# A change to a kernel

A Trainium2 kernel in raw Bass. Each change is traced through the code before it is run; then its result is given, and at the end why.

## The inputs

From the reference program:

~~~python
D_MODEL = 2048
BATCH = 1
SEQ = 512
DEPTH = 1
DEC_BATCH = 8
DEC_SEQ = 4
PAST_LEN = 4096
PAGE_SIZE = 128
N_META = 16
H_A = 4
DH_A = 128
D_A = H_A * DH_A
H_IDX = 16
D_IDX = 64
TOPK_MAX = 256
N_BUCKETS = 32
MAX_DIST = 128
Q_BLOCK = 128
H_B = 12
P_B = 64
D_B = H_B * P_B
N_B = 128
G_B = 2
CONV_W = 4
CONV_B = D_B + 2 * G_B * N_B
H_C = 6
DK_C = 128
DV_C = 128
D_C = H_C * DV_C
CONV_C = 2 * H_C * DK_C + H_C * DV_C
D_MIX = D_A + D_B + D_C
D_FF = 4 * D_MODEL
CHUNK = 64
EPS = 1e-6
ATTN_SCALE = DH_A ** -0.5
IDX_SCALE = (H_IDX * D_IDX) ** -0.5
SPLIT_SIZES = (D_A, D_A, D_A, H_IDX * D_IDX, D_IDX, H_IDX, D_B, CONV_B, H_B, CONV_C, D_C, H_C, H_C)
N_IN = sum(SPLIT_SIZES)
kernel_name = "hybrid_dsa_ssd_gdn_decode_step"
~~~

The reference program's inputs, by name, type and shape:

~~~text
x_prompt: float32 [1, 512, 2048]
x_sample: float32 [8, 4, 2048]
cache_k: float32 [1, 320, 128, 4, 128]
cache_v: float32 [1, 320, 128, 4, 128]
cache_kidx: float32 [1, 320, 128, 64]
page_table: int32 [8, 32]
state_ssm_conv: float32 [1, 8, 3, 1280]
state_ssm: float32 [1, 8, 12, 64, 128]
state_gdn_conv: float32 [1, 8, 3, 2304]
state_gdn: float32 [1, 8, 6, 128, 128]
meta_tokens: float32 [16, 2048]
rel_bias: float32 [32, 4]
norm_mix: float32 [1, 2048]
w_in: float32 [1, 2048, 7784]
q_norm: float32 [1, 128]
k_norm: float32 [1, 128]
ssm_conv_w: float32 [1, 4, 1280]
ssm_conv_b: float32 [1, 1280]
ssm_dt_bias: float32 [1, 12]
ssm_A_log: float32 [1, 12]
ssm_D: float32 [1, 12]
ssm_norm: float32 [1, 768]
gdn_conv_w: float32 [1, 4, 2304]
gdn_dt_bias: float32 [1, 6]
gdn_A_log: float32 [1, 6]
gdn_norm: float32 [1, 128]
w_out: float32 [1, 2048, 2048]
norm_mlp: float32 [1, 2048]
w_up: float32 [1, 2048, 8192]
w_down: float32 [1, 8192, 2048]
~~~

## The kernel

This version passes the check below. Parts that the changes do not touch are left out, as marked.

~~~python
from collections import namedtuple
from contextlib import ExitStack
import numpy as np
import concourse.bass as bass
from concourse import mybir
F32 = mybir.dt.float32
U32 = mybir.dt.uint32
I32 = mybir.dt.int32
ALU = mybir.AluOpType
ACT = mybir.ActivationFunctionType
AX = mybir.AxisListType
AP = bass.AP
P = 128
D = 2048
KT = D // P
SEQ, META = 512, 16
TP = SEQ + META
DB, DT = 8, 4
TS = DB * DT
TOK = TP + TS
HALF = TOK // 2
NT = [128, 128, 128, 128, TOK - 512]
TAIL = NT[4]
TAILP = TP - 512
HA, DH = 4, 128
DA = HA * DH
HI, DI = 16, 64
HB, PB, NB = 12, 64, 128
DBm = HB * PB
HC, DK = 6, 128
DC = HC * DK
CB = DBm + 4 * NB
CC = 3 * DC
NCONV = (CB + CC) // P
PAST, PAGE, PAGES = 4096, 128, 32
TOPP, TOPS = 128, 256
# ... lines 37 to 123 left out
class LoadAndNorm:
    def __init__(self, nc, dram, sb):
        self.nc, self.dram, self.sb = nc, dram, sb
    def enter(self, ctx, stage, ps):
        sem = lambda n: ctx.enter_context(self.nc.semaphore(f"ln_{n}"))
        sbuf = lambda n, s: ctx.enter_context(self.nc.sbuf_tensor(f"ln_{n}", s, F32))
# ... lines 130 to 152 left out
    def store_x(self, sp):
        sp.wait_ge(self.evac, 20)
        sp.dma_start(self.dram["xT"], self.xT[:, :, :].rearrange("p k t -> p (k t)")).then_inc(self.saved, 16)
    def tensor(self, pe):
        ident = self.sb["ident"]
        pe.wait_ge(self.sb["const_in"], 16 * self.sb["n_const"])
        for i in range(5):
            pe.wait_ge(self.x_in[i], 16 * len(tile_rows(i)))
            for g in range(4):
# ... lines 162 to 168 left out
                last.then_inc(self.turned, 1)
# ... lines 170 to 178 left out
    def squares(self, act):
        h, sb = self.sb["h"], self.sb
# ... lines 181 to 190 left out
    def roots_out(self, act):
        act.wait_ge(self.spread, 1)
        act.activation(self.rstd[:, 0:512], self.rstd_ps[0][:, :], ACT.Copy)
        act.activation(self.rstd[:, 512:TOK], self.rstd_ps[1][:, 0:TAIL], ACT.Copy).then_inc(self.rstd_ready, 1)
# ... lines 195 to 197 left out
    def turn_out(self, dve):
        for i in range(5):
            for g in range(4):
                n = 4 * i + g
                dve.wait_ge(self.turned, n + 1)
# ... lines 203 to 233 left out
XW = RAW + DB * 7
YW = XW - 3
FETCHED, DIRECT = tuple(range(10, 17)), tuple(range(19, 27))
AHEAD = FETCHED + DIRECT
class ConvAhead:
    def __init__(self, nc, dram, sb, first_load):
        self.nc, self.dram, self.sb, self.at = nc, dram, sb, first_load + DIRECT[0]
    def enter(self, ctx, stored, staged):
        sem = lambda n: ctx.enter_context(self.nc.semaphore(f"ca_{n}"))
        sbuf = lambda n, s: ctx.enter_context(self.nc.sbuf_tensor(f"ca_{n}", s, F32))
# ... lines 244 to 247 left out
        self.par = old[:, 3 * XW:3 * XW + 5 * len(AHEAD)].rearrange("p (f w) -> p f w", w=5)
        self.y, self.state = sbuf("y", [P, 2, YW]), sbuf("state", [P, len(AHEAD), DB, 3])
        self.par_in, self.zeroed, self.laid, self.tapped, self.conv, self.silu, self.chain = (
            sem(n) for n in ("par_in", "zeroed", "laid", "tapped", "conv", "silu", "chain"))
# ... lines 252 to 263 left out
    def sync(self, sp, n):
        if n == TOKEN_LOADS:
            for group, at in ((FETCHED, 0), (DIRECT, len(FETCHED))):
                to, of = slice(at, at + len(group)), slice(group[0], group[-1] + 1)
                sp.dma_start(self.par[:, to, :], self.dram["conv_par"][:, of, :]).then_inc(self.par_in, 16)
# ... lines 269 to 290 left out
    def first_tap(self, act, job, evac, evicted):
# ... lines 292 to 302 left out
        act.activation(own[:, :, 3:7], new, ACT.Copy).then_inc(self.laid, 1)
        act.wait_ge(self.laid, j + 1)
# ... lines 305 to 308 left out
    def taps(self, dve, job):
# ... lines 310 to 312 left out
        for i in range(1, 4):
            ins = dve.scalar_tensor_tensor(out=y, in0=x[:, i:i + YW], scalar=self.par[:, a, i:i + 1], in1=y,
                                           op0=ALU.mult, op1=ALU.add)
            if i < 3:
                ins.then_inc(self.chain, 1)
                dve.wait_ge(self.chain, 2 * j + i)
        ins.then_inc(self.conv, 1)
    def finish(self, act, job):
# ... lines 321 to 323 left out
        act.wait_ge(self.conv, j + 1)
# ... lines 325 to 332 left out
    def saved(self, act):
# ... lines 334 to 337 left out
def project_in(nc, dram, sb, plan, tag, banks, side=None, front=None, ahead=None):
# ... lines 339 to 341 left out
    with ExitStack() as ctx:
        sem = lambda n: ctx.enter_context(nc.semaphore(f"{tag}_{n}"))
        stage = ctx.enter_context(nc.sbuf_tensor(f"{tag}_stage", [P, 4, CH], F32))
        ps = [ctx.enter_context(nc.psum_tensor(f"{tag}_ps{n}", [P, CH], F32)) for n in range(banks)]
# ... lines 346 to 356 left out
        first_out = [sum(outputs(ld) for ld in loads[:n]) for n in range(N + 1)]
        staged_until = [sum(outputs(ld) for m, ld in enumerate(loads[:n]) if strip(m) is None) for n in range(N + 1)]
# ... lines 359 to 364 left out
        def bank_free(pe, b):
# ... lines 366 to 368 left out
            elif b - feature_out >= banks:
                pe.wait_ge(evac, b - banks + 1)
            elif feature_out:
                pe.wait_ge(evac, feature_out)
        steps_until = lambda n: sum(outputs(ld) == 0 for ld in loads[:n + 1])
        arrived = lambda n: 16 * sum(len(ld.segs) for ld in loads[:n + 1])
# ... lines 375 to 394 left out
        def _(sp):
            if front:
                front.sync(sp)
            for n, ld in enumerate(loads):
                half = ld.kn // PARTS
                for q in range(PARTS):
# ... lines 401 to 403 left out
                    for col, width in ld.segs:
                        k0 = ld.k0 + half * q
                        src = dram["w_in"][0, P * k0:P * (k0 + half), col:col + width]
# ... lines 407 to 415 left out
            if front:
                sp.wait_ge(front.saved, 16)
        @block.tensor
        def _(pe):
            if front:
                front.tensor(pe)
            for n, ld in enumerate(loads):
# ... lines 423 to 429 left out
                if ld.kind == "F":
                    for k in range(KT):
                        wait_for_split(k)
                        for a, x in ((0, 0), (0, 1), (1, 0)):
                            for y in range(2):
                                first, last = k == 0 and a == x == 0, k == KT - 1 and a == 1
                                if first:
                                    bank_free(pe, b + y)
                                ins = pe.matmul(bank_of(b + y)[:, 0:HALF], piece(a, k), f32r(h[:, x, k, two_halves(y)]),
                                                start=first, stop=last)
                                if last:
                                    ins.then_inc(product, 1)
                        if side and k == KT // 2 - 1:
                            side.tensor(pe, 2 * n)
                else:
                    for m in range(5):
                        tok = slice(P * m, P * (m + 1)) if m < 4 else slice(TOK - P, TOK)
                        for k in range(4):
# ... lines 448 to 451 left out
                            for a, x in ((0, 0), (1, 0), (0, 1)):
                                first, last = ld.step == k == a == x == 0, ld.step == 3 and k == 3 and x == 1
                                if first:
                                    bank_free(pe, b + m)
                                ins = pe.matmul(bank_of(b + m)[:, 0:w], f32r(h[:, x, ld.k0 + k, tok]), piece(a, k),
                                                start=first, stop=last)
                        if ld.step == 3:
                            ins.then_inc(product, 1)
                        elif m == 4:
                            ins.then_inc(stepped, 1)
# ... lines 462 to 464 left out
        def _(act):
# ... lines 466 to 471 left out
            if front:
                front.squares(act)
# ... lines 474 to 482 left out
            for n, ld in enumerate(loads):
                for x in range(outputs(ld)):
# ... lines 485 to 492 left out
                    else:
                        rows, cols = slice(0 if x < 4 else 64, P), ld.width
                        kept = slice(0 if x < 4 else P - TAIL, P)
# ... lines 496 to 514 left out
            if ahead:
                ahead.saved(act)
        @block.vector
        def _(dve):
# ... lines 519 to 536 left out
            if side:
                side.saved(dve)
# ... lines 539 to 554 left out
class Chain:
    def __init__(self, eng, sem):
        self.eng, self.sem, self.n = eng, sem, 0
    def __call__(self, ins):
        self.n += 1
        ins.then_inc(self.sem, 1)
        self.eng.wait_ge(self.sem, self.n)
# ... lines 562 to 581 stand in the diff
        par_in, zeroed = sem("conv_par_in"), sem("conv_zeroed")
# ... lines 583 to 590 stand in the diff
        before = lambda at: sum(f in nth for f in strips[0:at])
        own_before = lambda at: sum(f not in AHEAD for f in strips[0:at])
        brought = lambda at: strips[at] in AHEAD
        def dest(at):
            if brought(at):
                return done_ahead[:, AHEAD.index(strips[at]), :]
# ... lines 597 to 608 stand in the diff
        g_par_in, cleared, raw_in, g_chain, exp_u, ln_w, exp_b, rate_ready, g_ready, sums, cums, done = (
            sem(f"g_{n}") for n in ("par_in", "cleared", "raw_in", "chain", "exp_u", "ln_w", "exp_b", "rate_ready",
                                    "g_ready", "sums", "cums", "done"))
        za, wr, sq_ready, summed, root = (sem(f"g_{n}") for n in ("za", "wr", "sq_ready", "summed", "root"))
        g, dt, beta = sb["g"], sb["dt"], sb["beta"]
        block = ctx.enter_context(nc.Block())
        @block.sync
        def _(sp):
            def gate_inputs():
                for dst, name, at, n in ((bias, "ssm_dt_bias", 0, 12), (bias, "gdn_dt_bias", 12, 6),
# ... lines 619 to 629 left out
            for k, f in enumerate(own_at):
                if k >= RX:
                    sp.wait_ge(conv, k - RX + 1)
                sp.dma_start(xp[:, k % RX, 3:RAW], dram["projT"][R_CONV + P * strips[f]:R_CONV + P * (strips[f] + 1), :]
                             ).then_inc(x_in[k % RX], 16)
                if k == 0:
                    sp.dma_start(state[:, :, :, :], dram["conv_state"]).then_inc(par_in, 16)
                    sp.dma_start(par[:, :, :], dram["conv_par"]).then_inc(par_in, 16)
                if k == 2:
                    gate_inputs()
                if k in (1, 3):
                    half = slice(AHEAD_HALF * (k > 1), min(len(AHEAD), AHEAD_HALF * (1 + (k > 1))))
                    sp.dma_start(done_ahead[:, half, :], dram["convT"][:, half, :]).then_inc(ahead_in[k > 1], 16)
# ... lines 643 to 654 stand in the diff
            pool.memset(xp[:, :, 0:3], 0.0).then_inc(zeroed, 1)
            pool.wait_ge(par_in, 32)
            pool.wait_ge(zeroed, 1)
            for k, f in enumerate(own_at):
                x, own = xp[:, k % RX], xp[:, k % RX, RAW:XW].rearrange("p (b c) -> p b c", c=7)
                new = x[:, 3 + TP:RAW].rearrange("p (b c) -> p b c", c=DT)
# ... lines 661 to 671 stand in the diff
                k = own_before(f)
                if f in fed and fed.index(f) >= R:
                    act.wait_ge(turned, before(fed[fed.index(f) - R] + 1))
                act.wait_ge(conv, k + 1)
                act.activation(dest(f)[:, 0:TP], y[:, k % RY, 0:TP], ACT.Silu)
                own = y[:, k % RY, RAW:RAW + DB * 7 - 3]
                src = AP(tensor=own.tensor, offset=own.offset, ap=[list(own.ap[0]), [7, DB], [1, DT]])
                act.activation(dest(f)[:, TP:TOK].rearrange("p (b t) -> p b t", t=DT), src, ACT.Silu
                               ).then_inc(act_ready, 1)
            def tokens_out(f):
                n, turn = nth[strips[f]], before(f)
                act.wait_ge(turned, turn + 1)
                act.activation(sb["tm"][:, 0:4, n * P:(n + 1) * P], big[turn % 2][:, :, :], ACT.Copy)
                act.activation(sb["tm"][0:TAIL, 4, n * P:(n + 1) * P], small[turn % 2][0:TAIL, :], ACT.Copy
                               ).then_inc(small_out, 1)
            def gate_steps(f):
                if f == AT_GATES + 1:
# ... lines 689 to 691 left out
                    act.activation(u[:, :, :], w[:, :, :], ACT.Exp, scale=-1.0).then_inc(exp_u, 1)
                    act.activation(beta[:, :, :], raw[:, :, 18:24], ACT.Exp, scale=-1.0).then_inc(exp_b, 1)
                if f == AT_GATES + 3:
                    act.wait_ge(wr, 1)
                    act.activation(lw[:, :, :], w[:, :, :], ACT.Ln).then_inc(ln_w, 1)
                if f == AT_GATES + 8:
                    act.wait_ge(done, 1)
                    act.activation(sb["el"][:, :, :], pe_ps[:, :, :], ACT.Exp)
                    act.activation(sb["ecum"][:, :, :], sb["cum"][:, :, 0:18], ACT.Exp)
                    act.activation(sb["wend"][:, :, :], sb["wend"][:, :, :], ACT.Exp)
# ... lines 702 to 724 stand in the diff
            act.activation(rn[:, :, :], rn[:, :, :], ACT.Sqrt, bias=sb["eps"][:, 0:1]).then_inc(root, 1)
# ... lines 726 to 735 stand in the diff
                    step(dve.memset(rn[:, :, :], 1.0))
                    dve.wait_ge(g_par_in, 128)
                    dve.wait_ge(raw_in, 160)
                    step(dve.memset(sb["cum"][:, :, :], 0.0))
                    step(dve.tensor_tensor(z[:, :, :], raw[:, :, 0:18], bc(bias[:, :].unsqueeze(1), [P, 5, 18]), ALU.add))
                    dve.scalar_tensor_tensor(out=w[:, :, :], in0=z[:, :, :], scalar=-1.0, in1=z[:, :, :], op0=ALU.mult,
                                             op1=ALU.max).then_inc(za, 1)
                if f == AT_GATES + 2:
# ... lines 744 to 750 left out
                if f == AT_GATES + 4:
# ... lines 752 to 761 left out
                    for b in range(9):
                        ins = dve.tensor_scalar(by_block[0:TAIL, b, :], g[0:TAIL, 4, :], sb["members"][0:TAIL, b:b + 1], None,
                                                ALU.mult)
                    ins.then_inc(g_ready, 1)
# ... lines 766 to 768 left out
                if f == AT_GATES + 7:
                    dve.wait_ge(sums, 1)
                    dve.tensor_copy(sb["cum"][:, 0:4, :], ps[:, 0:4, :])
                    dve.tensor_copy(sb["cum"][0:TAIL, 4, :], ps[0:TAIL, 4, :]).then_inc(cums, 1)
                    dve.wait_ge(cums, 1)
                    dve.tensor_tensor(sb["wend"][:, :, :], sb["cum"][:, :, 18:36], sb["cum"][:, :, 0:18], ALU.subtract
                                      ).then_inc(done, 1)
                i = f - AT_SQUARES - 1
# ... lines 777 to 797 stand in the diff
            gate_step(dve.tensor_scalar(rn[:, :, 0:6], rn[:, :, 0:6], float(DK) ** -0.5, None, ALU.mult))
        @block.tensor
        def _(pe):
# ... lines 801 to 808 stand in the diff
                    pe.wait_ge(act_ready, own_before(f) + 1)
                for i in range(4):
                    pe.transpose(big[n % 2][:, i, :], dest(f)[:, P * i:P * (i + 1)], ident[:, :])
                pe.transpose(small[n % 2][0:TAIL, :], dest(f)[:, 512:TOK], ident[:, :]).then_inc(turned, 1)
            def gate_sums():
                pe.wait_ge(g_ready, 1)
                for i in range(5):
                    m = P * (i == 4)
                    n = NT[i]
                    pe.matmul(ps[0:n, i, 0:18], sb["upto"][0:n, m:m + n], g[0:n, i, :], start=True, stop=True)
                    pe.matmul(ps[0:n, i, 18:36], sb["same"][0:n, m:m + n], g[0:n, i, :], start=True, stop=True)
                    if i < 4:
                        pe.matmul(pe_ps[:, i, :], sb["ones"][:, :], g[:, i, :], start=True, stop=True)
# ... lines 822 to 835 stand in the diff
                    gate_sums()
def bc(ap, shape):
    return ap.broadcast_to(shape)
def in_turns(order, *streams):
    for who in order:
        next(streams[who], None)
# ... lines 842 to 851 left out
def scans(nc, dram, consts, sb):
    with ExitStack() as ctx:
        sem = lambda n: ctx.enter_context(nc.semaphore(f"sc_{n}"))
        sbuf = lambda n, s: ctx.enter_context(nc.sbuf_tensor(f"sc_{n}", s, F32))
        psum = lambda n: ctx.enter_context(nc.psum_tensor(f"sc_{n}", [P, 4, P], F32))
        tm, bcT, ys, yg, sT, st = (sb[n] for n in ("tm", "bcT", "y_ssd", "y_gdn", "sT", "st"))
# ... lines 858 to 862 left out
        s_names = ("rows_done", "g_done", "inter_done", "dif", "dec_ready", "w_ready", "gm_ready", "x_ready", "inter_out",
                   "intra", "intra_out", "s_done", "s_ready", "skip_ready", "chain")
# ... lines 865 to 869 left out
        kb = sbuf("kb", [P, DC])
# ... lines 871 to 877 left out
        p_names = ("level_in", "chain", "scaled", "kb_ready", "turned", "k_out", "kbq_out",
# ... lines 879 to 883 left out
        rn = sb["rn"]
# ... lines 885 to 895 left out
        def _(pe):
            ident = sb["ident"]
# ... lines 898 to 904 left out
            def states():
                for x, (kind, i) in enumerate(ITEMS):
                    tok = slice(P * i, P * (i + 1))
                    banks_free(x)
                    if kind == "ssd":
# ... lines 910 to 932 left out
                        for k in range(2):
                            last = pe.matmul(flat(e_ps[2 + k])[:, 0:384], tm[:, i, T_B + P * k:T_B + P * (k + 1)],
# ... lines 935 to 960 left out
            def inverses():
                yield
                for i in range(5):
# ... lines 964 to 966 left out
                    for h in range(HC):
# ... lines 968 to 970 left out
                        for x, src in enumerate((tm[0:n, i, T_GK + P * h:T_GK + P * (h + 1)], kb[0:n, P * h:P * (h + 1)],
                                                 tm[0:n, i, T_GQ + P * h:T_GQ + P * (h + 1)])):
                            last = pe.transpose(a_ps[h % 2][:, x, 0:n], src, ident[0:n, 0:n])
                        last.then_inc(p["turned"], 1)
# ... lines 975 to 988 left out
                    for lev in range(nlev(i)):
                        k = lev0(i) + lev
                        pe.wait_ge(p["m_ready"], k + 1)
                        for x, hs in sets:
                            if lev:
                                pe.wait_ge(t_ready[x], k)
                            for h in range(hs.start, hs.stop):
                                rhs = t[0:n, h, 0:n] if lev else ident[0:n, 0:n]
# ... lines 997 to 1013 left out
        def _(act):
# ... lines 1015 to 1032 left out
            def inverses():
                yield
                for i in range(5):
                    n = NT[i]
                    for h in range(HC):
                        act.wait_ge(p["turned"], 6 * i + h + 1)
# ... lines 1039 to 1054 left out
        def _(pool):
            def states():
                for kind, i in ITEMS:
                    if kind == "ssd":
# ... lines 1059 to 1062 left out
                        x = h3(tm[:, i, T_X:T_X + DBm], HB)
# ... lines 1064 to 1074 left out
                    else:
                        if i:
                            pool.wait_ge(d["s_done"], i)
                        k = tm[:, i, T_GK:T_GK + DC].rearrange("p (h e) -> p h e", h=HC)
# ... lines 1079 to 1108 left out
        def _(dve):
# ... lines 1110 to 1185 left out
            def scaled_inputs(i, part):
# ... lines 1187 to 1189 left out
                if part == 0:
                    dve.tensor_tensor(qk, qk, bc(rn[0:n, i, :].unsqueeze(2), [n, 12, P]), ALU.mult).then_inc(p["scaled"], 1)
                if part == 1:
                    dve.wait_ge(p["scaled"], i + 1)
                    if i:
                        dve.wait_ge(p["turned"], 6 * i)
# ... lines 1196 to 1200 left out
            def inverses():
# ... lines 1202 to 1204 left out
                for i in range(5):
# ... lines 1206 to 1208 left out
                    for h in range(HC):
                        dve.wait_ge(p["turned"], 6 * i + h + 1)
# ... lines 1211 to 1272 left out
def scans_tail(nc, dram, sb):
    with ExitStack() as ctx:
        sem = lambda n: ctx.enter_context(nc.semaphore(f"tl_{n}"))
        sbuf = lambda n, s: ctx.enter_context(nc.sbuf_tensor(f"tl_{n}", s, F32))
        psum = lambda n: ctx.enter_context(nc.psum_tensor(f"tl_{n}", [P, 4, P], F32))
        tm, bcT, ys, yg, sT, st = (sb[n] for n in ("tm", "bcT", "y_ssd", "y_gdn", "sT", "st"))
# ... lines 1279 to 1302 left out
        loaded, saved = sem("loaded"), sb["states_saved"]
# ... lines 1304 to 1311 left out
        def _(sp):
            for b in range(DB):
                sp.dma_start(st_smp[:, b], dram["state_gdn"][0, b].rearrange("h k v -> k h v")).then_inc(d["loaded"], 16)
            def load_z(i):
                rows = slice(P * i, P * (i + 1))
                sp.dma_start(z_tok[:, i % 2, 0:DBm], dram["projN"][rows, N_ZB:N_ZB + DBm]).then_inc(z_in[i % 2], 16)
                sp.dma_start(z_tok[:, i % 2, DBm:], dram["projN"][rows, N_ZC:N_ZC + DC]).then_inc(z_in[i % 2], 16)
# ... lines 1319 to 1330 left out
            sp.dma_start(tail[:, DBm:2 * DBm], dram["projN"][tok, N_ZC:N_ZC + DC]).then_inc(tg["z_tail"], 16)
            sp.wait_ge(d["st_ready"], 1)
            sp.dma_start(dram["gdn_prompt"][0, 0].rearrange("h k v -> k h v"), st[:, :, :]).then_inc(saved, 16)
            sp.wait_ge(s["sT_out"], 2)
            sp.dma_start(nat(dram["ssm_prompt"][0, 0]), s_out[:, :, :]).then_inc(saved, 16)
            sp.wait_ge(s["upd_out"], 12)
            for b in range(DB):
                sp.dma_start(nat(dram["ssm_sample"][0, b]), s_nat[:, b]).then_inc(saved, 16)
            sp.wait_ge(tg["z_tail"], 32)
        @block.gpsimd
        def _(pool):
# ... lines 1342 to 1351 left out
            pool.memset(bcT[:, :, 0:TAIL * (1 + DB)], 0.0).then_inc(kbq_zero, 1)
# ... lines 1353 to 1397 left out
        def _(pe):
            ident = sb["ident"]
            def ssd():
# ... lines 1401 to 1410 left out
                for q in range(24):
# ... lines 1412 to 1416 left out
                    last.then_inc(s["turned"], 1)
# ... lines 1418 to 1494 left out
        def _(act):
            def ssd():
# ... lines 1497 to 1499 left out
                for q in range(24):
                    act.wait_ge(s["turned"], q + 1)
# ... lines 1502 to 1523 left out
            def gating():
                for pair in ((0, 1), (2, 3)):
# ... lines 1526 to 1529 left out
                    for i in pair:
# ... lines 1531 to 1537 left out
                        act.activation(z_tok[:, i % 2, 0:DC], yg[:, i, :], ACT.Square).then_inc(tg["sq_c"], 1)
# ... lines 1539 to 1547 left out
        def _(dve):
            s_step, d_step = Chain(dve, s["chain"]), Chain(dve, d["chain"])
            def ssd():
# ... lines 1551 to 1593 left out
                dve.wait_ge(s["turned"], 24)
# ... lines 1595 to 1667 left out
def gate_and_norm(nc, dram, sb):
    with ExitStack() as ctx:
        sem = lambda n: ctx.enter_context(nc.semaphore(f"gn_{n}"))
# ... lines 1671 to 1673 left out
        ps = [ctx.enter_context(nc.psum_tensor(f"gn_ps{n}", [P, 4, P], F32)) for n in range(8)]
# ... lines 1675 to 1684 left out
        def _(act):
# ... lines 1686 to 1694 left out
            for i in range(5):
                m = NT[i]
                for g in range(3):
                    c = 3 * i + g
                    act.wait_ge(s["turned"], c + 1)
# ... lines 1700 to 1713 left out
        def _(dve):
# ... lines 1715 to 1720 left out
            dve.tensor_reduce(ss[0:n, 4, 2:8], sq[:, :].rearrange("p (h e) -> p h e", h=HC), AX.X, ALU.add).then_inc(s["ss_c"], 1)
# ... lines 1722 to 1727 left out
        def _(pe):
            for i in range(5):
# ... lines 1730 to 1732 left out
                for g in range(3):
# ... lines 1734 to 1740 left out
                    last.then_inc(s["turned"], 1)
KB = 12
UNITS = D // P
TM = TOK - META
UW = KB * P
HM = (TOK - META) // 2
# ... lines 1747 to 1751 left out
    while any(at is not None for at in due):
# ... lines 1753 to 1764 left out
def attend_and_project(nc, dram, consts, sb):
    with ExitStack() as ctx:
        sem = lambda n: ctx.enter_context(nc.semaphore(f"ao_{n}"))
        sbuf = lambda n, s: ctx.enter_context(nc.sbuf_tensor(f"ao_{n}", s, F32))
# ... lines 1769 to 1798 left out
        WIDE = TP // 2
# ... lines 1800 to 1805 left out
        first_use, use = {}, 0
        user = []
        for step in order:
# ... lines 1809 to 1811 left out
        nth = {step[1:]: n for n, step in enumerate(order)}
# ... lines 1813 to 1824 left out
        bank = lambda step: s_ps[first_use[step] % 2]
        both = lambda step: [(s_ps[(first_use[step] + x) % 2], part) for x, part in wide]
# ... lines 1827 to 1905 left out
        def _(pe):
            def weights():
                for n in range(UNITS):
                    for k in range(KB):
# ... lines 1910 to 1916 left out
                        for a, b in ((0, 0), (0, 1), (1, 0)):
                            w = f32r(ring[:, n % 2, a, P * k:P * (k + 1)])
                            for half in range(2):
                                first, last = k == 0 and a == b == 0, k == KB - 1 and a == 1
                                if first and n >= 2:
                                    pe.wait_ge(s["added"], 2 * (n - 2) + half + 1)
                                ins = pe.matmul(w_ps[2 * (n % 2) + half][:, 0:HM], w, f32r(mh[:, b, k, kept_half(half)]),
                                                start=first, stop=last)
                                if last:
                                    ins.then_inc(s["product"], 1)
# ... lines 1927 to 1989 left out
        def _(act):
# ... lines 1991 to 2008 left out
            def positive():
                for due, kind, i, h in order:
                    step = (kind, i, h)
                    if kind == "i":
                        yield due + 1.2
                        act.wait_ge(s["score"], nth[step] + 1)
# ... lines 2015 to 2017 left out
                    if kind == "w":
                        yield due + 1.5
                        act.wait_ge(s["score"], nth[step] + 1)
# ... lines 2021 to 2086 left out
        def _(dve):
# ... lines 2088 to 2114 left out
            def add_head(i, h):
                x = sc[:, i % 3, 0:keys[i]]
                dve.wait_ge(s["relu_out"], relus(i, h) + 1)
                if h == 0:
                    if i >= 3:
                        dve.wait_ge(s["bm_ready"], HA * (i - 2))
                    ins = dve.tensor_scalar(x, relu[:, 0, 0:keys[i]], wi[:, i, 0:1], None, ALU.mult)
                else:
                    ins = dve.scalar_tensor_tensor(out=x, in0=relu[:, h % 2, 0:keys[i]], scalar=wi[:, i, h:h + 1],
                                                   in1=x, op0=ALU.mult, op1=ALU.add)
                ins.then_inc(s["acc"], 1)
# ... lines 2126 to 2128 left out
            def logits(i, h):
# ... lines 2130 to 2132 left out
                dve.wait_ge(s["score"], nth["h", i, h] + 1)
# ... lines 2134 to 2143 left out
                dve.tensor_reduce(mx[0:n, c % 2:c % 2 + 1], one, AX.X, ALU.max, negate=True).then_inc(s["lg_ready"], 1)
# ... lines 2145 to 2153 left out
            def attend():
# ... lines 2155 to 2165 left out
                for i in range(1, 5):
                    n = rows[i]
                    x = sc[0:n, i % 3, 0:keys[i]]
                    for r in range(TOPP // 8):
# ... lines 2170 to 2174 left out
                        if i == 3 and r == 10:
                            dve.wait_ge(s["score"], nth["s", 4, 0] + 1)
                            dve.wait_ge(s["bm_ready"], HA * 2)
                            for ps, part in both(("s", 4, 0)):
                                ins = dve.tensor_copy(sc[0:TAILP, 1, part], ps[0:TAILP, 0:WIDE])
                            ins.then_inc(s["sums_out"], 1)
# ... lines 2181 to 2235 left out
R_MOD, R_QPOS, R_HEAD, R_BATCH, R_OWN = 0, 1, 2, 2 + HA, 2 + HA + DB
T_REP, T_CAUSAL, T_NEWPOS = 0, NROW, NROW + DT
def sample_scores(nc, dram, consts, sb):
    with ExitStack() as ctx:
        sem = lambda n: ctx.enter_context(nc.semaphore(f"ss_{n}"))
        sbuf = lambda n, s, t=F32: ctx.enter_context(nc.sbuf_tensor(f"ss_{n}", s, t))
        psum = lambda n, s: ctx.enter_context(nc.psum_tensor(f"ss_{n}", s, F32))
        GR, NG = 4, PAST // 512
        pt_i, ptf, offs = sbuf("pt_i", [P, DB * NG], I32), sbuf("ptf", [P, DB * NG]), sbuf("offs", [P, DB * NG], U32)
        raw, laid = sbuf("raw", [P, GR, 2, 4 * DI]), sbuf("laid", [P, 2, 4, 2, DI])
# ... lines 2246 to 2266 left out
        def _(pool):
            pool.wait_ge(s["offs_ready"], 1)
            table = dram["cache_kidx"][0].rearrange("n (r x) d -> (n r) (x d)", x=4)
            for n, (g, p) in enumerate(units):
                if n >= GR:
                    pool.wait_ge(s["laid"], n - GR + 1)
# ... lines 2273 to 2278 left out
        def _(dve):
# ... lines 2280 to 2305 left out
            def scores_out(g):
                dve.wait_ge(s["summed"], 4 * g + 4)
                seg, at = rows_of(g // 4), 512 * (g % 4)
                dve.tensor_copy(sc[seg, at:at + 512], c_ps[g % 2][seg, :]).then_inc(s["sc_out"], 1)
            for n, (g, p) in enumerate(units):
                dve.wait_ge(s["turned"], n + 1)
# ... lines 2312 to 2318 left out
            dve.wait_ge(s["summed"], len(units) + 1)
# ... lines 2320 to 2325 left out
        def _(act):
            def lay(n):
                act.wait_ge(keys_in[n % GR], 32 * (n // GR + 1))
                if n >= 2:
                    act.wait_ge(s["turned"], n - 1)
                act.activation(laid[:, n % 2], raw[:, n % GR].rearrange("p x (r d) -> p r x d", r=4), ACT.Copy
                               ).then_inc(s["laid"], 1)
# ... lines 2333 to 2339 left out
            for n in range(len(units)):
# ... lines 2341 to 2343 left out
                if n >= 2:
                    act.wait_ge(s["summed"], n - 1)
                act.activation(relu[:, n % 2, :], s_ps[n % 2][:, :], ACT.Relu).then_inc(s["relu_ready"], 1)
            act.wait_ge(s["scored"], len(units) + 1)
            act.wait_ge(s["summed"], len(units))
            act.activation(relu[:, 0, 0:16], s_ps[0][:, 0:16], ACT.Relu).then_inc(s["relu_ready"], 1)
        @block.tensor
        def _(pe):
# ... lines 2352 to 2363 left out
            def turn(n):
                pe.wait_ge(s["laid"], n + 1)
# ... lines 2366 to 2404 left out
        self.nc, self.dram, self.sb = nc, dram, sb
# ... lines 2406 to 2413 left out
        s, sb, gains, ss, ps = self.s, self.sb, self.gains, self.ss, self.ps
        chosen, step = Chain(dve, self.chosen), Chain(dve, s["chain"])
# ... lines 2416 to 2429 left out
                dve.tensor_reduce(ss, self.sq, AX.X, ALU.add).then_inc(s["summed"], 1)
# ... lines 2431 to 2443 left out
        s, sb, dram = self.s, self.sb, self.dram
# ... lines 2445 to 2478 left out
class ChooseThenAttend:
# ... lines 2480 to 2518 left out
    def saved(self, dve):
        self.attend.saved(dve)
class AttendSample:
    dve_lows = DVE_LOWS
    def __init__(self, nc, dram, consts, sb):
        self.nc, self.dram, self.consts, self.sb = nc, dram, consts, sb
    def enter(self, ctx):
        nc = self.nc
        sbuf = lambda n, s, t=F32: ctx.enter_context(nc.sbuf_tensor(f"as_{n}", s, t))
# ... lines 2528 to 2531 left out
        self.drop, self.bias, self.near, self.dist = (
            sbuf(n, [P, w]) for n, w in (("drop", 32), ("bias", NSEL), ("near", NSEL), ("dist", NSEL)))
# ... lines 2534 to 2547 left out
        small, pos_bank, dead_bank, self.o_ps = psum("small"), psum("pos_bank"), psum("dead_bank"), psum("o_bank")
# ... lines 2549 to 2640 left out
    def vector(self, dve):
        s, N, sb = self.s, self.N, self.sb
        pos, dead, phys, hit, capped, jump = self.pos, self.dead, self.phys, self.hit, self.capped, self.jump
        bias, near, dist, drop, p, o, prod = self.bias, self.near, self.dist, self.drop, self.p, self.o, self.prod
        col = lambda at, n=1: sb["c_rows"][:, at:at + n]
        step = Chain(dve, s["chain"])
# ... lines 2647 to 2652 left out
        first, backwards = rows_of(0), lambda ap: AP(tensor=ap.tensor, offset=ap.offset + TOPS - 1,
# ... lines 2654 to 2730 left out
                dve.tensor_reduce(self.ss[0:NT[i], :], self.sq[0:NT[i], :, :], AX.X, ALU.add).then_inc(s["summed"], 1)
# ... lines 2732 to 2734 left out
        for h in range(1, HA):
            ins = dve.scalar_tensor_tensor(out=o[:, :], in0=self.o_ps[:, DH * h:DH * (h + 1)], scalar=col(R_HEAD + h),
# ... lines 2737 to 2743 left out
    def saved(self, dve):
# ... lines 2745 to 2751 left out
    def scalar(self, act, place):
# ... lines 2753 to 2780 left out
        if place % 2 == 1 and 1 <= i <= 5:
            act.wait_ge(s["summed"], i)
            act.activation(self.ss[0:NT[i - 1], :], self.ss[0:NT[i - 1], :], ACT.Sqrt, bias=self.sb["eps"][0:NT[i - 1], 0:1],
                           scale=1.0 / DH).then_inc(s["root"], 1)
# ... lines 2785 to 2805 left out
        s, sb, N, eye = self.s, self.sb, self.N, self.sb["ident"]
# ... lines 2807 to 2868 left out
PIECE = 1024
# ... lines 2870 to 2883 left out
    at = {"11": 2, "12": 0, "21": 1, "22": 3, "sum": 4, "spare": 5}
# ... lines 2885 to 2887 left out
        at = {"11": at["spare"], "12": at["11"], "21": at["sum"], "22": at["21"], "sum": at["12"], "spare": at["22"]}
    return out
def output_and_mlp(nc, dram, sb):
    with ExitStack() as ctx:
        sem = lambda n: ctx.enter_context(nc.semaphore(f"om_{n}"))
        sbuf = lambda n, s: ctx.enter_context(nc.sbuf_tensor(f"om_{n}", s, F32))
# ... lines 2894 to 2896 left out
        rstd, small = handed[:, 6 * PIECE:6 * PIECE + TM], sbuf("small", [P, 3 * HM])
        ps = ctx.enter_context(nc.psum_tensor("om_ps", [P, BANKS, CH], F32))
# ... lines 2899 to 3139 left out
        def _(dve):
# ... lines 3141 to 3154 left out
                    dve.tensor_tensor(at["sum"], at["21"], at["22"], ALU.add).then_inc(s_done, 1)
# ... lines 3156 to 3239 left out
            def gather(q, idx):
                ip, b = (q - UPS) % IPS, bank_of(q, idx)
                first, half = ((0, 0), (0, 0), (0, 1), (2, 1), (2, 1), (0, 1), (2, 0))[idx]
# ... lines 3243 to 3311 left out
        def _(act):
# ... lines 3313 to 3375 left out
            for n in range(piece(0, 2), piece(QUADS, 3)):
                q, idx = divmod(n - OUT_PIECES, 7)
                done_q, done = divmod(n - OUT_PIECES - 3, 7)
                if n == piece(0, 3):
                    act.wait_ge(summed, KT)
                    act.activation(rstd.rearrange("p (a t) -> p a t", a=2), ps[:, 6:8, 0:HM], ACT.Sqrt,
                                   bias=sb["eps"][:, 0:1], scale=1.0 / D).then_inc(rooted, 1)
# ... lines 3383 to 3399 left out
def build(nc, dram, consts):
    with ExitStack() as ctx:
# ... lines 3402 to 3404 left out
        sbuf = lambda n, s, t=F32: ctx.enter_context(nc.sbuf_tensor(n, s, t))
        sb = {}
# ... lines 3407 to 3410 left out
        sb["states_saved"] = ctx.enter_context(nc.semaphore("states_saved"))
# ... lines 3412 to 3482 left out
def kernel(**inputs):
# ... lines 3484 to 3488 left out
    arrays, dram, consts = {}, {}, {}
# ... lines 3490 to 3498 left out
    bias = _np.concatenate([inputs["ssm_conv_b"][0], _np.zeros(CC, _np.float32)])
    conv = _np.concatenate([taps, bias[None]], axis=0).reshape(5, NCONV, P).transpose(2, 1, 0)
# ... lines 3501 to 3510 left out
        dram[name] = nc.dram_tensor(f"out_{name}", shape, F32, kind="ExternalOutput").ap()
# ... lines 3512 to 3520 left out
~~~

## The check

Each version is built for the chip and then run in the instruction-level simulator with its race detector on. The run must end, and the outputs must be finite and agree with the reference within bounds. A version can fail by a data race, a semaphore race, a deadlock, NaN or inf, wrong values, a read of memory that it has not written, or a refusal by the build. The simulator fills memory that was never written with NaN and refuses most reads of bytes that still belong to an earlier tile.

## Change 1, to the kernel above

~~~diff
--- before.py
+++ after.py
@@ -562,20 +562,21 @@
 F_B, F_C, F_Q = 6, 8, 10
 T_X, T_B, T_GQ, T_GK, T_GV = 0, 6 * P, 8 * P, 14 * P, 20 * P
 TM_COLS = 26 * P
-AT_GATES, AT_SQUARES, L3_AT = 4, 18, 10
+AT_GATES, AT_SQUARES, L3_AT, TAPS_ON = 4, 18, 17, 2
+STATE_GROUPS = ((0, 4), (4, 4), (8, 2), (10, 4), (14, 4), (18, 4), (22, 4), (26, 2))
 STRIPS = (17, 10, 18, 11, 0, 12, 13, 1, 14, 15, 2, 16, 19, 20, 21, 3, 22, 4, 23, 5, 24, 6, 25, 7, 26, 8, 9, 27)
 def convolve(nc, dram, consts, sb):
     with ExitStack() as ctx:
         sem = lambda n: ctx.enter_context(nc.semaphore(n))
         sbuf = lambda n, s: ctx.enter_context(nc.sbuf_tensor(n, s, F32))
-        R, RX, RY = 3, 5, 3
+        R, RX, RY = 3, 6, 5
         xp = sbuf("conv_x", [P, RX, XW])
         y = sbuf("conv_y", [P, RY, YW])
         done_ahead = sbuf("conv_ahead", [P, len(AHEAD), TOK])
         par, state = sbuf("conv_par", [P, NCONV, 5]), sbuf("conv_state", [P, NCONV, DB, 3])
         feat = sbuf("conv_feat", [P, R, TOK])
-        xlast, last3 = sbuf("conv_xlast", [P, NCONV, 9 * DT]), sbuf("conv_last3", [P, NCONV, 27])
-        last3_t = sbuf("conv_last3_t", [27, NCONV * P])
+        xlast, last3 = sbuf("conv_xlast", [P, NCONV, 9 * DT]), sbuf("conv_last3", [P, 27 * NCONV])
+        last3_t = sbuf("conv_last3_t", [108, len(STATE_GROUPS), P])
         big = [ctx.enter_context(nc.psum_tensor(f"conv_big{n}", [P, 4, P], F32)) for n in range(2)]
         small = [ctx.enter_context(nc.psum_tensor(f"conv_small{n}", [P, P], F32)) for n in range(2)]
         l3 = [ctx.enter_context(nc.psum_tensor(f"conv_l3_{n}", [P, 4, P], F32)) for n in range(2)]
@@ -583,8 +584,8 @@
         x_in, ahead_in = [sem(f"conv_x_in{n}") for n in range(RX)], [sem(f"conv_ahead_in{n}") for n in range(2)]
         xlast_in, last3_ready = sem("conv_xlast_in"), sem("conv_last3_ready")
         laid, first, conv, act_ready, turned = sem("laid"), sem("first_tap"), sem("conv_done"), sem("silu_ready"), sem("turned")
-        small_out, l3_turned, l3_out, saved, chain = (
-            sem("small_out"), sem("l3_turned"), sem("l3_out"), sem("conv_saved"), sem("conv_chain"))
+        small_out, dve_out, l3_turned, l3_out, saved, chain = (
+            sem("small_out"), sem("dve_out"), sem("l3_turned"), sem("l3_out"), sem("conv_saved"), sem("conv_chain"))
         turned_f = [f for f in range(NCONV) if not F_C <= f < F_Q]
         nth = {f: n for n, f in enumerate(turned_f)}
         strips = STRIPS
@@ -597,12 +598,17 @@
             return sb["bcT"][:, strips[at] - F_B, :] if F_B <= strips[at] < F_Q else feat[:, fed.index(at) % R, :]
         own_at = [at for at in range(NCONV) if not brought(at)]
         AHEAD_HALF = (len(AHEAD) + 1) // 2
+        copied_by_dve = lambda at: brought(at) and AHEAD.index(strips[at]) % 2 == 1 and strips[at] in nth
+        out_of_dve = lambda at: sum(copied_by_dve(b) for b in range(at))
+        out_of_act = lambda at: before(at) - out_of_dve(at)
+        turn_at = [at for at in range(NCONV) if strips[at] in nth]
         fed = [at for at in range(NCONV) if strips[at] not in AHEAD and not F_B <= strips[at] < F_Q]
         raw, bias, alog = sbuf("g_raw", [P, 5, 24]), sbuf("g_bias", [P, 18]), sbuf("g_alog", [P, 18])
         z, u, w, lw, t = (sbuf(f"g_{n}", [P, 5, 18]) for n in "z u w lw t".split())
         rate = sbuf("g_rate", [P, 18])
         by_block = sbuf("g_by_block", [P, 9, 18])
-        squares = done_ahead[:, 0:3, :].rearrange("p f t -> p (f t)")[:, 0:2 * DC].rearrange("p (h e) -> p h e", h=2 * HC)
+        squares = [done_ahead[:, 3 * x:3 * x + 3, :].rearrange("p f t -> p (f t)")[:, 0:2 * DC].rearrange(
+            "p (h e) -> p h e", h=2 * HC) for x in range(2)]
         rn = sb["rn"]
         ps = ctx.enter_context(nc.psum_tensor("g_ps", [P, 5, 36], F32))
         pe_ps = ctx.enter_context(nc.psum_tensor("g_el", [P, 13, 18], F32))
@@ -643,12 +649,16 @@
                 if k == RX - 1:
                     sp.dma_start(xlast[:, :, 0:9 * DT - 1], dram["projT"][R_CONV:R_CONV + NCONV * P, TP - 3:TOK].rearrange(
                         "(f p) t -> p f t", p=P)).then_inc(xlast_in, 16)
-            sp.wait_ge(l3_out, NCONV // 4)
-            outs = [("ssm_conv_prompt", "ssm_conv_sample", 0, CB), ("gdn_conv_prompt", "gdn_conv_sample", CB, CC)]
-            for prompt, sample, at, n in outs:
-                sp.dma_start(dram[prompt][0, 0], last3_t[0:3, at:at + n]).then_inc(saved, 16)
-                sp.dma_start(dram[sample][0].rearrange("b j f -> (b j) f"), last3_t[3:27, at:at + n]).then_inc(saved, 16)
-            sp.wait_ge(saved, 64)
+            for q, (first_f, w) in enumerate(STATE_GROUPS):
+                sp.wait_ge(l3_out, q + 1)
+                for j in range(w):
+                    col = P * (first_f + j)
+                    prompt, sample, col = ("ssm_conv_prompt", "ssm_conv_sample", col) if col < CB else (
+                        "gdn_conv_prompt", "gdn_conv_sample", col - CB)
+                    sp.dma_start(dram[prompt][0, 0, :, col:col + P], last3_t[27 * j:27 * j + 3, q, :]).then_inc(saved, 16)
+                    sp.dma_start(dram[sample][0, :, :, col:col + P].rearrange("b j f -> (b j) f"),
+                                 last3_t[27 * j + 3:27 * (j + 1), q, :]).then_inc(saved, 16)
+            sp.wait_ge(saved, 32 * NCONV)
         @block.gpsimd
         def _(pool):
             pool.memset(raw[:, :, :], 0.0).then_inc(cleared, 1)
@@ -661,11 +671,13 @@
                 pool.wait_ge(x_in[k % RX], 16 * (k // RX + 1))
                 pool.tensor_copy(own[:, :, 0:3], state[:, strips[f], :, :])
                 pool.tensor_copy(own[:, :, 3:7], new).then_inc(laid, 1)
-                if k == RX - 1:
+                if k == RX:
                     pool.wait_ge(xlast_in, 16)
-                    pool.tensor_copy(last3[:, :, :].rearrange("p f (b c) -> p f b c", c=3),
-                                     xlast[:, :, :].rearrange("p f (b c) -> p f b c", c=DT)[:, :, :, 0:3]
-                                     ).then_inc(last3_ready, 1)
+                if k >= RX and k - RX < 4:
+                    for f, w in STATE_GROUPS[2 * (k - RX):2 * (k - RX) + 2]:
+                        pool.tensor_copy(
+                            last3[:, 27 * f:27 * (f + w)].rearrange("p (j b c) -> p j b c", c=3, j=w),
+                            xlast[:, f:f + w, :].rearrange("p j (b c) -> p j b c", c=DT)[:, :, :, 0:3]).then_inc(last3_ready, 1)
         @block.scalar
         def _(act):
             def silu(f):
@@ -702,23 +714,25 @@
                 i = f - AT_SQUARES
                 if 0 <= i < 5:
                     n = NT[i]
-                    act.wait_ge(small_out, before(AT_SQUARES - 3))
-                    if i:
-                        act.wait_ge(summed, i)
-                    act.activation(squares[0:n, :, :], sb["tm"][0:n, i, T_GQ:T_GV].rearrange("p (h e) -> p h e", h=12),
+                    act.wait_ge(small_out, out_of_act(AT_SQUARES - 3))
+                    act.wait_ge(dve_out, out_of_dve(AT_SQUARES - 3))
+                    if i >= 2:
+                        act.wait_ge(summed, i - 1)
+                    act.activation(squares[i % 2][0:n, :, :], sb["tm"][0:n, i, T_GQ:T_GV].rearrange("p (h e) -> p h e", h=12),
                                    ACT.Square).then_inc(sq_ready, 1)
             act.wait_ge(par_in, 32)
             for f in range(NCONV + 3):
-                if f < NCONV and not brought(f):
-                    k = own_before(f)
-                    act.wait_ge(laid, k + 1)
-                    if k >= RY:
-                        act.wait_ge(act_ready, k - RY + 1)
-                    act.activation(y[:, k % RY, :], xp[:, k % RX, 0:YW], ACT.Identity, bias=par[:, strips[f], 4:5],
-                                   scale=par[:, strips[f], 0:1]).then_inc(first, 1)
+                for at in range(0 if f == 0 else f + TAPS_ON, min(NCONV, f + TAPS_ON + 1)):
+                    if not brought(at):
+                        k = own_before(at)
+                        act.wait_ge(laid, k + 1)
+                        if k >= RY:
+                            act.wait_ge(act_ready, k - RY + 1)
+                        act.activation(y[:, k % RY, :], xp[:, k % RX, 0:YW], ACT.Identity, bias=par[:, strips[at], 4:5],
+                                       scale=par[:, strips[at], 0:1]).then_inc(first, 1)
                 if 2 <= f <= NCONV + 1 and not brought(f - 2):
                     silu(f - 2)
-                if f >= 3 and strips[f - 3] in nth:
+                if f >= 3 and strips[f - 3] in nth and not copied_by_dve(f - 3):
                     tokens_out(f - 3)
                 gate_steps(f)
             act.wait_ge(summed, 5)
@@ -726,10 +740,15 @@
         @block.vector
         def _(dve):
             step, gate_step = Chain(dve, chain), Chain(dve, g_chain)
-            def last3_copy(g):
-                dve.wait_ge(l3_turned, 4 * g + 4)
-                dve.tensor_copy(last3_t[:, 4 * g * P:4 * (g + 1) * P].rearrange("p (a b) -> p a b", a=4),
-                                l3[g % 2][0:27, :, :]).then_inc(l3_out, 1)
+            def last3_copy(q):
+                w = STATE_GROUPS[q][1]
+                dve.wait_ge(l3_turned, q + 1)
+                dve.tensor_copy(last3_t[0:27 * w, q, :], l3[q % 2][0:27 * w, q // 2, :]).then_inc(l3_out, 1)
+            def tokens_out(f):
+                n, turn = nth[strips[f]], before(f)
+                dve.wait_ge(turned, turn + 1)
+                dve.tensor_copy(sb["tm"][:, 0:4, n * P:(n + 1) * P], big[turn % 2][:, :, :])
+                dve.tensor_copy(sb["tm"][0:TAIL, 4, n * P:(n + 1) * P], small[turn % 2][0:TAIL, :]).then_inc(dve_out, 1)
             def gate_steps(f):
                 step = gate_step
                 if f == AT_GATES:
@@ -777,21 +796,24 @@
                 if 0 <= i < 5:
                     n = NT[i]
                     dve.wait_ge(sq_ready, i + 1)
-                    dve.tensor_reduce(rn[0:n, i, :], squares[0:n, :, :], AX.X, ALU.add).then_inc(summed, 1)
+                    dve.tensor_reduce(rn[0:n, i, :], squares[i % 2][0:n, :, :], AX.X, ALU.add).then_inc(summed, 1)
             dve.wait_ge(par_in, 32)
-            for f in range(NCONV + 2):
-                if f < NCONV and not brought(f):
-                    k = own_before(f)
-                    dve.wait_ge(first, k + 1)
-                    for i in range(1, 4):
-                        ins = dve.scalar_tensor_tensor(out=y[:, k % RY, :], in0=xp[:, k % RX, i:i + YW],
-                                                       scalar=par[:, strips[f], i:i + 1], in1=y[:, k % RY, :],
-                                                       op0=ALU.mult, op1=ALU.add)
-                        if i < 3:
-                            step(ins)
-                    ins.then_inc(conv, 1)
-                if f >= L3_AT + 2 and (f - L3_AT - 2) % 2 == 0 and (f - L3_AT - 2) // 2 < NCONV // 4:
-                    last3_copy((f - L3_AT - 2) // 2)
+            for f in range(NCONV + 3):
+                for at in range(0 if f == 0 else f + 1, min(NCONV, f + 2)):
+                    if not brought(at):
+                        k = own_before(at)
+                        dve.wait_ge(first, k + 1)
+                        for i in range(1, 4):
+                            ins = dve.scalar_tensor_tensor(out=y[:, k % RY, :], in0=xp[:, k % RX, i:i + YW],
+                                                           scalar=par[:, strips[at], i:i + 1], in1=y[:, k % RY, :],
+                                                           op0=ALU.mult, op1=ALU.add)
+                            if i < 3:
+                                step(ins)
+                        ins.then_inc(conv, 1)
+                if 3 <= f and copied_by_dve(f - 3):
+                    tokens_out(f - 3)
+                if 0 <= f - L3_AT - 1 < len(STATE_GROUPS):
+                    last3_copy(f - L3_AT - 1)
                 gate_steps(f)
             dve.wait_ge(root, 1)
             gate_step(dve.reciprocal(rn[:, :, :], rn[:, :, :]))
@@ -801,8 +823,10 @@
             ident = sb["ident"]
             def turn(f):
                 n = before(f)
-                if n >= 2:
-                    pe.wait_ge(small_out, n - 1)
+                if n >= 2 and copied_by_dve(turn_at[n - 2]):
+                    pe.wait_ge(dve_out, out_of_dve(turn_at[n - 2]) + 1)
+                elif n >= 2:
+                    pe.wait_ge(small_out, out_of_act(turn_at[n - 2]) + 1)
                 if brought(f):
                     pe.wait_ge(ahead_in[AHEAD.index(strips[f]) // AHEAD_HALF], 16)
                 else:
@@ -822,14 +846,12 @@
                 pe.matmul(pe_ps[:, 4:13, :], sb["ones"][0:TAIL, :], by_block[0:TAIL, :, :], start=True, stop=True
                           ).then_inc(sums, 1)
             for f in range(NCONV + 1):
-                c = f - L3_AT
-                if 0 <= c < NCONV // 2 and c % 2 == 0:
-                    if c == 0:
-                        pe.wait_ge(last3_ready, 1)
-                    if c >= 4:
-                        pe.wait_ge(l3_out, c // 2 - 1)
-                    for j in range(4):
-                        pe.transpose(l3[c // 2 % 2][0:27, j, :], last3[:, 2 * c + j, :], ident[:, :]).then_inc(l3_turned, 1)
+                q = f - L3_AT
+                if 0 <= q < len(STATE_GROUPS):
+                    first_f, w = STATE_GROUPS[q]
+                    pe.wait_ge(last3_ready, q + 1)
+                    pe.transpose(l3[q % 2][0:27 * w, q // 2, :], last3[:, 27 * first_f:27 * (first_f + w)], ident[:, :]
+                                 ).then_inc(l3_turned, 1)
                 if f >= 1 and strips[f - 1] in nth:
                     turn(f - 1)
                 if f == AT_GATES + 6:
~~~

### Trace

1. The diff, hunk by hunk.
 - Constants: `L3_AT` 10 to 17, new `TAPS_ON = 2`, `STATE_GROUPS` (8 groups). `RX` 5 to 6, `RY` 3 to 5. `last3` becomes flat, `last3_t` becomes [108, 8, 128].
 - Semaphores: new `dve_out`.
 - Helpers: `copied_by_dve`, `out_of_dve`, `out_of_act`, `turn_at`; `squares` becomes two views of `done_ahead`.
 - Sync: state stores per group and strip, with a final wait of 32 * NCONV.
 - Pool: the `last3` copy is split over k = 6..9.
 - Scalar: squares double-buffered, first taps two positions ahead, some `tokens_out` dropped.
 - Vector: taps one position ahead, own `tokens_out`, `last3_copy` per group.
 - Tensor: bank waits in `turn` split by copier; one `l3` transpose per group; the waits on `l3_out` are gone.

2. Numbers. CB = 768 + 512 = 1280 and CC = 2304, so NCONV = 28. `AHEAD` is 10..16 and 19..26, 15 strips. Own positions are 0, 2, 4, 7, 10, 15, 17, 19, 21, 23, 25, 26, 27 (13). Positions copied by Vector (odd index in `AHEAD`: strips 11, 13, 15, 19, 21, 23, 25) are 3, 6, 9, 12, 14, 18, 22. Space: y and x grow by 2 * 616 + 619 = 1851 floats per partition, and `last3_t` shrinks from 3584 to 1024. The total falls.

3. Do the rings hold? The x load waits `conv` at `k - RX + 1`, so k = 6 waits for the taps of k = 0, and the Pool writes follow `x_in`. The first tap waits `act_ready` at `k - RY + 1`. Could that stop Scalar on itself? The tap for k = 5 (position 15) is issued at f = 13 and needs silu of position 0, issued at f = 2. For k = 12 (position 27) it is at f = 25 and needs k = 7 (position 19), issued at f = 21. The prior silu is always earlier on the queue. Vector's taps for position p stand at iteration p - 1, Scalar's first tap at p - 2 and the silu at p + 2. No cycle.

4. Are `xlast` and `last3` in order? The load is sent at k = 5 with no `conv` wait before it. Pool waits `xlast_in` at k = 6, then makes groups 0 and 1; k = 9 makes groups 6 and 7. Each copy increments `last3_ready`, and PE waits `q + 1`. For w = 4 the view is j = 4, b = 9, c = 3, so 108 columns, matching `xlast[:, f:f+w, ...][..., 0:3]`. Element 35 of `xlast`, which is never loaded, has c = 3 and is skipped. Pool at k = 9 needs `conv` 4 only, so PE's wait of 8 at f = 24 is met.

5. Are the stores right? Group q puts strip j on rows 27j..27j+26 of `last3_t[:, q, :]`: 3 prompt rows, 24 sample rows. Strips below 10 have col under 1280 and go to the ssm outputs; group (8, 2) ends exactly there. Each strip has two stores, 56 * 16 = 896 = 32 * 28. The sample view merges b and j with strides 3F and F, which is regular. These close.

6. Are the token copies ordered? `turn` n reuses bank n % 2 and waits for the copier of `turn_at[n - 2]`. For n = 5 (position 5), turn 3 is position 3, copied by Vector: the wait is `dve_out >= 0 + 1`. For n = 6, turn 4 was Scalar's: `out_of_act(4) + 1` = 4 - 1 + 1 = 4, the fourth Scalar copy (positions 0, 1, 2, 4). Exact. The Vector copies leave through `dve_out` on the second of two in-order copies. PSUM to SBUF fp32 is legal for Vector.

7. Squares: view 1 covers indices 3..5 of `done_ahead`, strips 13, 14, 15 at positions 6, 8, 9. At f = 18 Scalar waits both counts for positions 0..14, which proves those transposes have read. Strips 10..21 fill `T_GQ:T_GV`, and the last of them is position 14, so both the data and the counts cover it. Square i waits `summed` i - 1, the reduce of i - 2, which used the same view. 3 * 560 = 1680 holds 1536. Vector's last needed copy is at its iteration 17, before the first reduce at 19. This closes.

8. The removed wait. Each `l3` tensor is [P, 4, P] fp32, 4 * 128 * 4 = 2048 bytes, one whole bank. PE now writes `l3[q % 2][0:27 * w, q // 2, :]` after `pe.wait_ge(last3_ready, q + 1)` alone; the old `pe.wait_ge(l3_out, c // 2 - 1)` is deleted. Slots differ, so no byte is reused: q = 0 is bank 0 slot 0, q = 2 bank 0 slot 1. But Vector reads slot 0 in `last3_copy(0)`, and PE writes slot 1 of the same bank on the same partitions 0..107. The Trainium skill, on its PSUM page, says two engines in one bank and quadrant at once raise a collision even at disjoint columns, so the question is whether something else orders them.

9. Looking for an order. `last3_copy(q)` stands in Vector iteration 18 + q, after `tokens_out(15 + q)`. PE writes group q + 2 in its iteration 19 + q, after `turn(17 + q)`.
 - That turn waits for the copy of position 15 + q. If Vector made it (q = 3, position 18), the `dve_out` increment comes before `last3_copy(3)` on the queue, so it proves nothing about that read.
 - If position 17 + q is own, `act_ready` needs silu at Scalar iteration 19 + q, which needs taps from Vector iteration 16 + q.
 - Scalar's earlier gate step, square i = q, waits `summed` q - 1, the reduce at Vector iteration 17 + q: after `last3_copy(q - 1)`, not q.
 - `last3_ready` comes from Pool, which depends on `conv` 4 at most.
 For q = 0: `turn(17)` reaches Vector iteration 16 at most, while the read is in 18. For q = 5, at PE iteration 24, `turn(22)` waits the Scalar copy of position 20, and nothing later. `l3_out` is awaited only by sync. No edge exists for q = 0..5.

10. Would it bite? At q = 3 PE is released by the Vector copy just before the read of bank 1, then issues five transposes and the `l3` transpose of group 5 into bank 1. The two are close in time but overlap is not certain on every schedule. A detector that goes by ordering in the bank reports it anyway; one that goes by bytes alone does not.

11. Weighing. Rings, counts, shapes and stores close, and no deadlock appears. The one fault found is the unordered PE write and Vector read in each `l3` bank, left after the waits on `l3_out` went. It should surface as a bank conflict, with passing left open if only bytes or actual overlap count.

Verdict before the run: it fails with a data race (chance of passing: 42 in 100).

### Result

The version failed with a data race.

~~~text
PsumBankConflict: PSUM bank conflict (core 0): PE WRITE(conv_l3_0) and the earlier DVE READ(conv_l3_0) both use PSUM bank 4, partitions 0-31, and nothing orders them: the earlier instruction is DVE instruction #672 and engine PE is only synchronized with DVE instructions through #668.
Prior Instruction I-11315 : DVE TensorCopy wait:S[l3_turned]>=1 out=[dt.float32@conv_last3_t_set:[[1024, 108], [1, 128]]] in=[dt.float32@conv_l3_0_set:[[512, 108], [1, 128]]]  update:S[l3_out]++1
Current Instruction I-11528 :  PE Matmult wait:S[conv_last3_ready]>=3 out=[dt.float32@conv_l3_0_set+128:[[512, 54], [1, 128]]] in=[dt.float32@ident_set:[[128, 128], [1, 128]], dt.float32@conv_last3_set+216:[[756, 128], [1, 54]]] start_tensor_calc=True stop_tensor_calc=True is_transpose=True tile_size=(128, 64) tile_position=(0, 0)  update:S[l3_turned]++1
~~~

## Trying a fix

Steps 8 and 9 found this: DVE #672 is `last3_copy(0)` reading `conv_l3_0`, I-11528 is group 2's transpose into bank 4, and PE knows DVE only through #668. PE must wait for group q - 2's copy, `l3_out` at q - 1, covering both banks.

~~~diff
--- before.py
+++ after.py
@@ -851,4 +851,6 @@
                     first_f, w = STATE_GROUPS[q]
                     pe.wait_ge(last3_ready, q + 1)
+                    if q >= 2:
+                        pe.wait_ge(l3_out, q - 1)
                     pe.transpose(l3[q % 2][0:27 * w, q // 2, :], last3[:, 27 * first_f:27 * (first_f + w)], ident[:, :]
                                  ).then_inc(l3_turned, 1)
~~~

Copies raise `l3_out` in group order, so q - 1 proves that group q - 2 has left the bank. PE waits in iteration 17 + q for a copy in Vector iteration 16 + q. Vector's token copy just before it needs only `turn(13 + q)`, from PE iteration 14 + q, so no cycle appears. No space or count changes. The remaining risk is a later fault that the stop at group 2 hid, such as in the stores; it looks small. Chance of passing: 90 in 100.

The patched version passed the check.

The run confirms that waiting for group q - 2's copy removes the reported conflict and leaves the outputs within bounds; the patched version was not run on a chip. The message names `conv_l3_0` alone, so the same fault in `conv_l3_1` rests on the code. The patch cures the fault. It gives up the overlap of PE's next write in a bank with Vector's copy from it, as the removed wait did.

## Why change 1 failed

The deciding rule is order per bank and quadrant, not per byte. It stands in the message and on the PSUM page of the Trainium skill, where a TensorE write overlapping a VectorE read there raises `PSUM_COLLISION` and mostly spoils the read. Before the change, `pe.wait_ge(l3_out, c // 2 - 1)` gave that order. A chip run that overlaps the two would be harmed; not run.

The trace in hindsight. The forecast of a data race was right, and steps 8 and 9 decided it.

Step 9 has a false clause: "`turn(17)` reaches Vector iteration 16 at most". It reaches 17. `silu(17)` follows the first square on Scalar, which waits `dve_out` for 5, the count completed by `tokens_out(14)` in Vector iteration 17; `turn(16)` waits for that copy too. The read is in iteration 18, so the finding stands. Step 8's "same partitions 0..107" is also too wide for group 2: it has two strips, so its transpose writes partitions 0..53, which still overlap the read.

Step 10 left open a checker that goes by bytes alone; the message settles that it goes by bank. The patched version passed, so no later fault was hidden behind this one in the check.

To carry over. When reused PSUM slots become separate slots of one bank and a wait is dropped with the reuse, check that accesses by two different engines to the same bank and quadrant are still ordered by something else, since disjoint columns do not separate them; different quadrants do.
